# A change to a kernel

A Trainium2 kernel in Tile for eight cores. Each change is traced through the code before it is run; then its result is given, and at the end why.

## The inputs

From the reference program:

~~~python
D_MODEL = 1024
BATCH = 1
SEQ = 512
DEPTH = 1
MIX_WIDTH = 512
RG_BLOCKS = 8
RG_BLOCK = MIX_WIDTH // RG_BLOCKS
RG_C = 8.0
CONV_WIDTH = 4
SB_HEADS = 8
SB_HEAD_DIM = MIX_WIDTH // SB_HEADS
Q_BLOCK = 128
HG_HEADS = 4
HG_KEY_DIM = MIX_WIDTH // HG_HEADS
HG_VAL_DIM = MIX_WIDTH // HG_HEADS
HG_CHUNK = 64
D_FF = 4 * D_MODEL
N_BRANCH = 3
N_NORMS = 4
EPS = 1e-6
LB_FLOOR = 1e-30
IN_WIDTHS = (MIX_WIDTH,) * 8 + (D_MODEL,) * 3
D_IN = 8 * MIX_WIDTH + 3 * D_MODEL
kernel_name = "hybrid_rglru_stickbreak_hgrn2_trunk"
_drawn_inputs = setup_float32
def setup_float32(seed: int = 0) -> dict:
    key = jax.random.key(0)
    ks = jax.random.split(key, 20)
    f32 = jnp.float32
    nrm = lambda k, s: jax.random.normal(k, s, f32)
    x = nrm(ks[0], (BATCH, SEQ, D_MODEL))
    ln_gains = 1.0 + 0.02 * nrm(ks[1], (DEPTH, N_NORMS, D_MODEL))
    w_in = nrm(ks[2], (DEPTH, D_MODEL, D_IN)) * D_MODEL ** -0.5
    conv_w = nrm(ks[3], (DEPTH, CONV_WIDTH, MIX_WIDTH)) * CONV_WIDTH ** -0.5
    conv_b = 0.01 * nrm(ks[4], (DEPTH, MIX_WIDTH))
    rg_w_a = nrm(ks[5], (DEPTH, RG_BLOCKS, RG_BLOCK, RG_BLOCK)) * RG_BLOCK ** -0.5
    rg_b_a = 0.01 * nrm(ks[6], (DEPTH, MIX_WIDTH))
    rg_w_x = nrm(ks[7], (DEPTH, RG_BLOCKS, RG_BLOCK, RG_BLOCK)) * RG_BLOCK ** -0.5
    rg_b_x = 0.01 * nrm(ks[8], (DEPTH, MIX_WIDTH))
    u = jax.random.uniform(ks[9], (DEPTH, MIX_WIDTH), f32, minval=0.9, maxval=0.999)
    p = u ** (1.0 / RG_C)
    rg_lambda = jnp.log(p) - jnp.log1p(-p)
    lb_logits = 0.1 * nrm(ks[10], (DEPTH, MIX_WIDTH))
    hgrn_norm = 1.0 + 0.02 * nrm(ks[11], (DEPTH, HG_VAL_DIM))
    w_branch = nrm(ks[12], (DEPTH, N_BRANCH, MIX_WIDTH, D_MODEL)) * MIX_WIDTH ** -0.5
    w_out = nrm(ks[13], (DEPTH, D_MODEL, D_MODEL)) * D_MODEL ** -0.5
    w_up = nrm(ks[14], (DEPTH, D_MODEL, D_FF)) * D_MODEL ** -0.5
    w_down = nrm(ks[15], (DEPTH, D_FF, D_MODEL)) * D_FF ** -0.5
    return {"x": x, "ln_gains": ln_gains, "w_in": w_in, "conv_w": conv_w, "conv_b": conv_b,
            "rg_w_a": rg_w_a, "rg_b_a": rg_b_a, "rg_w_x": rg_w_x, "rg_b_x": rg_b_x,
            "rg_lambda": rg_lambda, "lb_logits": lb_logits, "hgrn_norm": hgrn_norm,
            "w_branch": w_branch, "w_out": w_out, "w_up": w_up, "w_down": w_down}
def setup_float32(seed=0):
    import zlib
    import numpy as np
    out = dict(_drawn_inputs(seed))
    spreads = {}
    factors = {}
    for name, (base, spread) in spreads.items():
        noise = np.random.default_rng([zlib.crc32(name.encode()), seed]).standard_normal(out[name].shape)
        drawn = base * np.exp(spread * noise) if base else spread * noise
        out[name] = __import__('jax').numpy.asarray(drawn.astype(out[name].dtype))
    for name, factor in factors.items():
        out[name] = (out[name] * factor).astype(out[name].dtype)
    return out
def setup_inputs():
    return {k: jnp.asarray(v).astype(jnp.bfloat16) for k, v in setup_float32(0).items()}
~~~

## The kernel

This version passes the check below. Lines that stand in the diff are not repeated here, as marked.

~~~python
import math
from concourse import mybir
import concourse.bass as bass
from concourse.masks import make_identity
bf = mybir.dt.bfloat16
f32 = mybir.dt.float32
AF = mybir.ActivationFunctionType
ALU = mybir.AluOpType
G8 = [list(range(8))]
ALLC = ("core_a", "core_b", "hbm")
def input_shard_spec():
    return {
        "w_up": (None, None, ALLC),
        "w_down": (None, ALLC, None),
        "conv_w": (None, None, ALLC),
        "conv_b": (None, ALLC),
        "rg_w_a": (None, ALLC, None, None),
        "rg_w_x": (None, ALLC, None, None),
        "rg_b_a": (None, ALLC),
        "rg_b_x": (None, ALLC),
        "rg_lambda": (None, ALLC),
        "hgrn_norm": (None, "hbm"),
    }
def kernel(tc, ins, outs):
    nc = tc.nc
    out = outs[0]
    ds = bass.ds
    V, S, P, T = nc.vector, nc.scalar, nc.gpsimd, nc.tensor
    x = ins["x"][0]
    w_in = ins["w_in"][0]
    with tc.sbuf_pool(name="sb", bufs=1) as sb, tc.psum_pool(name="ps", bufs=6) as pp, \
            tc.psum_pool(name="acc", bufs=1) as pa, \
            tc.manual_schedule(engines={mybir.EngineType.PE, mybir.EngineType.Activation, mybir.EngineType.Pool}):
        def ps(shape, dt=f32):
            return pp.tile(shape, dt, name="bank")
# ... lines 36 to 42 stand in the diff
        win = sb.tile([128, 8, 1024], bf, name="win", tag="big16")
        head = pid // 2
        def wload(eng, c0, n, off):
            eng.dma_start(out=win[:, :, c0:c0 + n],
                          in_=w_in[:, ds(off, n)].rearrange("(k p) n -> p k n", p=128))
        g0 = sb.tile([128, 8], bf, name="g0")
        cw = sb.tile([64, 4], bf, name="cw")
        cb = sb.tile([128, 1], bf, name="cb")
        bax = sb.tile([128, 1], bf, name="bax")
# ... lines 52 to 59 stand in the diff
        wload(nc.sync, 384, 64, pid * 64 + 512)
        wload(nc.sync, 448, 64, pid * 64 + 1024)
        wload(nc.sync, 512, 64, pid * 64)
        wload(nc.sync, 576, 64, pid * 64 + 3584)
        wload(nc.sync, 640, 384, pid * 384 + 4096)
        with nc.allow_non_contiguous_dma(reason="small per-channel vectors"):
            nc.sync.dma_start(out=cw[:], in_=ins["conv_w"][0].rearrange("k p -> p k"))
            for h in range(2):
                nc.sync.dma_start(out=cb[h * 64:(h + 1) * 64, :], in_=ins["conv_b"][0].rearrange("(p o) -> p o", o=1))
            nc.sync.dma_start(out=bax[0:64, :], in_=ins["rg_b_a"][0].rearrange("(p o) -> p o", o=1))
            nc.sync.dma_start(out=bax[64:128, :], in_=ins["rg_b_x"][0].rearrange("(p o) -> p o", o=1))
            nc.sync.dma_start(out=hgn[64:128, :], in_=ins["hgrn_norm"][0].rearrange("(p o) -> p o", o=1))
        nc.sync.dma_start(out=wax[:, 0:64], in_=ins["rg_w_a"][0, 0])
        nc.sync.dma_start(out=wax[:, 64:128], in_=ins["rg_w_x"][0, 0])
        wb = sb.tile([128, 3, 4, 1024], bf, name="wb", tag="big24")
        for br in range(3):
            nc.sync.dma_start(out=wb[:, br], in_=ins["w_branch"][0, br].rearrange("(j p) n -> p j n", p=128))
# ... lines 77 to 87 stand in the diff
        nc.sync.dma_start(out=wd[:], in_=ins["w_down"][0].rearrange("(k p) n -> p k n", p=128))
        zerom = sb.tile([128, 512], bf, name="zerom")
        V.memset(zerom[:], 0.0)
        nhalf = sb.tile([128, 1], f32, name="nhalf")
        P.memset(nhalf[:], -0.5)
        ident = sb.tile([128, 128], bf, name="ident")
        make_identity(nc, ident[:])
        negm = sb.tile([128, 128], bf, name="negm")
        P.affine_select(out=negm[:], in_=zerom[:, 0:128], pattern=[[-1, 128]], compare_op=ALU.is_gt, fill=-1e30,
                        base=0, channel_multiplier=1)
        onesm = sb.tile([128, 128], bf, name="onesm")
        V.memset(onesm[:], 1.0)
        masks = sb.tile([128, 6, 128], bf, name="masks")
        V.memset(masks[:, 1:6, :], 0.0)
        A3 = sb.tile([128, 4, 128], bf, name="A3")
        V.memset(A3[:], 0.0)
        epst = sb.tile([128, 1], f32, name="epst")
        V.memset(epst[:], 1e-6)
        warm = ps([128, 512])
        for _ in range(22):
            T.matmul(warm[:], zerom[:, 0:128], zerom[:], start=True, stop=True)
        dsg = sb.tile([128, 1], f32, name="dsg")
        S.activation(out=dsg[:], in_=zerom[:, 0:1], func=AF.Exp)
        g0f = sb.tile([128, 8], f32, name="g0f")
        V.tensor_copy(out=g0f[:], in_=g0[:])
        hT = sb.tile([128, 8, 512], bf, name="hT", tag="big8")
        fps = ps([128, 512])
        qps = ps([128, 512])
        vi = sb.tile([128, 4, 128], bf, name="vi")
        vps = ps([128, 4, 128])
        def stats(b):
            junk = sb.tile([128, 1024], bf, name="junk", bufs=2)
            ssq = sb.tile([128, 1], f32, name=f"ssq{b}")
            S.activation(out=junk[:], in_=xb[b][:], func=AF.Square, accum_out=ssq[:])
            ms = sb.tile([128, 1], f32, name=f"ms{b}")
            V.tensor_scalar(out=ms[:], in0=ssq[:], scalar1=1.0 / 1024, scalar2=1e-6, op0=ALU.mult, op1=ALU.add)
            inv = sb.tile([128, 1], f32, name=f"inv{b}")
            P.tensor_tensor(out=inv[:], in0=ms[:], in1=nhalf[:], op=ALU.pow)
            return inv
        invs = [stats(b) for b in range(4)]
        def norm_block(b):
            xs = sb.tile([128, 1024], bf, name="xs", bufs=2)
            V.tensor_scalar(out=xs[:], in0=xb[b][:], scalar1=invs[b][:], scalar2=None, op0=ALU.mult)
            tp = ps([128, 8, 128], bf)
            for k in range(8):
                T.transpose(tp[:, k, :], xs[:, k * 128:(k + 1) * 128], ident[:])
            if b == 1:
                for k in range(8):
                    S.activation(out=hT[:, k, b * 128:(b + 1) * 128], in_=tp[:, k, :], func=AF.Copy,
                                 scale=g0f[:, k:k + 1])
            else:
                V.tensor_tensor(out=hT[:, :, b * 128:(b + 1) * 128], in0=tp[:],
                                in1=g0f[:, :, None].to_broadcast([128, 8, 128]), op=ALU.mult)
        def fq(b, pst, c0):
            t = slice(b * 128, (b + 1) * 128)
            for k in range(8):
                T.matmul(pst[:, t], win[:, k, c0:c0 + 128], hT[:, k, t], start=(k == 0), stop=(k == 7))
        def vv(b):
            t = slice(b * 128, (b + 1) * 128)
            for k in range(8):
                T.matmul(vps[:, b, :], hT[:, k, t], win[:, k, 256:384], start=(k == 0), stop=(k == 7))
        def proj(c0):
            p_ = ps([128, 512])
            for k in range(8):
                T.matmul(p_[:], win[:, k, c0:c0 + 128], hT[:, k, :], start=(k == 0), stop=(k == 7))
            return p_
        norm_block(0)
        norm_block(1)
        fq(0, fps, 0)
        norm_block(2)
        fq(1, fps, 0)
        fq(0, qps, 128)
        norm_block(3)
        fq(1, qps, 128)
        fq(2, fps, 0)
        fq(2, qps, 128)
        vv(0)
        vv(1)
        fq(3, fps, 0)
        fq(3, qps, 128)
        vv(2)
        vv(3)
        lamf = sb.tile([64, 1], f32, name="lamf")
        V.tensor_copy(out=lamf[:], in_=lam[:])
        la = sb.tile([64, 1], f32, name="la")
        S.activation(out=la[:], in_=lamf[:], func=AF.Abs)
        S.activation(out=la[:], in_=la[:], func=AF.Exp, scale=-1.0)
        S.activation(out=la[:], in_=la[:], func=AF.Ln, bias=1.0)
        P.tensor_copy(out=masks[:, 0, :], in_=ident[:])
        for i in range(5):
            m = 1 << i
            v = masks[:, 1 + i, :].rearrange("p (n two m) -> p n two m", two=2, m=m)[:, :, 1, :]
            o = onesm[:].rearrange("p (n two m) -> p n two m", two=2, m=m)[:, :, 1, :]
            n = 128 // (2 * m)
            P.affine_select(out=v, in_=o, pattern=[[-2 * m, n], [0, m]], compare_op=ALU.is_ge, fill=0.0,
                            base=0, channel_multiplier=1)
            P.affine_select(out=v, in_=v, pattern=[[2 * m, n], [0, m]], compare_op=ALU.is_gt, fill=0.0,
                            base=m, channel_multiplier=-1)
        sf = sb.tile([128, 512], f32, name="sf")
        S.activation(out=sf[:], in_=fps[:], func=AF.Sigmoid)
        kk = sb.tile([128, 512], bf, name="kk")
        S.activation(out=kk[:], in_=fps[:], func=AF.Sigmoid, scale=-1.0)
        sq = sb.tile([128, 512], bf, name="sq")
        S.activation(out=sq[:], in_=qps[:], func=AF.Sigmoid)
        S.copy(out=vi[:], in_=vps[:])
        E = sb.tile([128, 512], f32, name="E1")
        V.tensor_scalar(out=E[:], in0=sf[:], scalar1=1e-30, scalar2=None, op0=ALU.add)
        qq = sb.tile([128, 512], bf, name="qq")
        V.tensor_tensor(out=qq[:], in0=qps[:], in1=sq[:], op=ALU.mult)
        Qr = sb.tile([128, 512], f32, name="Qr")
        V.tensor_tensor(out=Qr[:], in0=qq[:], in1=E[:], op=ALU.mult)
        Kr = sb.tile([128, 512], f32, name="Kr")
        P.tensor_copy(out=Kr[:], in_=kk[:])
        qkps = proj(384)
        rgps = proj(512)
        Lt = {}
        def level(m):
            nonlocal E
            L = sb.tile([128, 512], bf, name=f"L{m}")
            Lv = L[:].rearrange("p (n two m) -> p n two m", two=2, m=m)
            Qv = Qr[:].rearrange("p (n two m) -> p n two m", two=2, m=m)
            Kv = Kr[:].rearrange("p (n two m) -> p n two m", two=2, m=m)
            P.tensor_copy(out=Lv[:, :, 0, :], in_=Kv[:, :, 0, :])
            S.copy(out=Lv[:, :, 1, :], in_=Qv[:, :, 1, :])
            Lt[m] = L
            if m < 256:
                n = 512 // (2 * m)
                Ev = E[:].rearrange("p (n two) -> p n two", two=2)
                P.tensor_tensor(out=Kv[:, :, 0, :], in0=Kv[:, :, 0, :],
                                in1=Ev[:, :, 1:2].to_broadcast([128, n, m]), op=ALU.mult)
                V.tensor_tensor(out=Qv[:, :, 1, :], in0=Qv[:, :, 1, :],
                                in1=Ev[:, :, 0:1].to_broadcast([128, n, m]), op=ALU.mult)
# ... lines 220 to 242 stand in the diff
        for k in range(4):
            V.tensor_scalar(out=dg[:, k, :].rearrange("p (h f) -> p h f", h=2),
                            in0=ident[0:64, 0:64][:, None, :].to_broadcast([64, 2, 64]), scalar1=cwf[:, k:k + 1],
                            scalar2=None, op0=ALU.mult)
        cbf = sb.tile([128, 1], f32, name="cbf")
        V.tensor_copy(out=cbf[:], in_=cb[:])
        baxf = sb.tile([128, 1], f32, name="baxf")
        V.tensor_copy(out=baxf[:], in_=bax[:])
        lm = sb.tile([64, 1], f32, name="lm")
        V.tensor_scalar(out=lm[:], in0=lamf[:], scalar1=-1.0, scalar2=0.0, op0=ALU.mult, op1=ALU.max)
        chalf = sb.tile([64, 1], f32, name="chalf")
# ... lines 254 to 259 stand in the diff
            for tb, off in parts:
                n = 128 * (tb + 1)
                T.matmul(zp[:, off:off + n], qT[:, tb * 128:(tb + 1) * 128], kT[:, 0:n], start=True, stop=True,
# ... lines 263 to 314 stand in the diff
            T.matmul(ops[:, tblk * 128:(tblk + 1) * 128], vi[:, sblk, 64:128], A[:, col:col + 128],
                     start=False, stop=True, skip_group_check=True)
        def scores(lt, rt):
            sc = ps([128, 4, 128])
            for b in range(4):
                t = slice(b * 128, (b + 1) * 128)
                T.matmul(sc[:, b, :], lt[:, t], rt[:, t], start=True, stop=True)
            return sc
        def masked(i, sc):
            A = sb.tile([128, 512], bf, name="A", bufs=4)
            V.tensor_tensor(out=A[:].rearrange("p (b t) -> p b t", b=4), in0=sc[:],
                            in1=masks[:, i:i + 1, :].to_broadcast([128, 4, 128]), op=ALU.mult)
            return A
        def av4(A):
            for b in range(4):
# ... lines 330 to 343 stand in the diff
        order = [(3, s) for s in range(4)] + [(2, s) for s in range(3)] + [(0, 0)] + [(1, s) for s in range(2)]
        where = {p: i for i, p in enumerate(order)}
        for lo, hi in ((0, 8), (8, 10)):
            wtp = ps([128, hi - lo, 128], bf)
            for i in range(lo, hi):
# ... lines 349 to 514 stand in the diff
~~~

## The check

Each version is built for the chip and then run in the instruction-level simulator with its race detector on. The run must end, and the outputs must be finite and agree with the reference within bounds. A version can fail by a data race, a semaphore race, a deadlock, NaN or inf, wrong values, a read of memory that it has not written, or a refusal by the build. The simulator fills memory that was never written with NaN and refuses most reads of bytes that still belong to an earlier tile. Tile gives a tile its slot at its first write; tiles of one tag take their slots in the order in which the code first writes them, while other ready work may be reordered; a deadlock over slots is found when the kernel is built.

## Change 1, to the kernel above

~~~diff
--- before.py
+++ after.py
@@ -36,7 +36,7 @@
         xb = [sb.tile([128, 1024], bf, name=f"xin{b}") for b in range(4)]
         lam = sb.tile([64, 1], bf, name="lam")
         with nc.allow_non_contiguous_dma(reason="small per-channel vectors"):
-            nc.scalar.dma_start(out=lam[:], in_=ins["rg_lambda"][0].rearrange("(p o) -> p o", o=1))
+            nc.gpsimd.dma_start(out=lam[:], in_=ins["rg_lambda"][0].rearrange("(p o) -> p o", o=1))
         for b in range(4):
             nc.sync.dma_start(out=xb[b][:], in_=x[b * 128:(b + 1) * 128, :])
         pid = nc.partition_id()
@@ -52,8 +52,8 @@
         hgn = sb.tile([128, 1], bf, name="hgn")
         wax = sb.tile([64, 128], bf, name="wax")
         with nc.allow_non_contiguous_dma(reason="small per-channel vectors"):
-            nc.scalar.dma_start(out=g0[:], in_=ins["ln_gains"][0, 0].rearrange("(k p) -> p k", p=128))
-        wload(nc.scalar, 0, 128, head * 128 + 2560)
+            nc.gpsimd.dma_start(out=g0[:], in_=ins["ln_gains"][0, 0].rearrange("(k p) -> p k", p=128))
+        wload(nc.sync, 0, 128, head * 128 + 2560)
         wload(nc.sync, 128, 128, head * 128 + 2048)
         wload(nc.sync, 256, 64, pid * 64 + 1536)
         wload(nc.sync, 320, 64, pid * 64 + 3072)
@@ -77,11 +77,15 @@
         wo = sb.tile([128, 8, 1024], bf, name="wo")
         nc.sync.dma_start(out=wo[:], in_=ins["w_out"][0].rearrange("(k p) n -> p k n", p=128))
         xo = sb.tile([128, 512], bf, name="xo")
-        gb = sb.tile([128, 3, 512], bf, name="gb")
+        gb = sb.tile([128, 2, 512], bf, name="gb")
         for h in range(2):
             nc.sync.dma_start(out=xo[h * 64:(h + 1) * 64, :], in_=x[ds(pid * 64, 64), h * 512:(h + 1) * 512])
             nc.sync.dma_start(out=gb[h * 64:(h + 1) * 64],
-                              in_=ins["ln_gains"][0, 1:4, h * 512:(h + 1) * 512][None].to_broadcast([64, 3, 512]))
+                              in_=ins["ln_gains"][0, 1:3, h * 512:(h + 1) * 512][None].to_broadcast([64, 2, 512]))
+        g3 = sb.tile([128, 256], bf, name="g3")
+        for q in range(4):
+            nc.sync.dma_start(out=g3[q * 32:(q + 1) * 32],
+                              in_=ins["ln_gains"][0, 3:4, q * 256:(q + 1) * 256].to_broadcast([32, 256]))
         wu = sb.tile([128, 8, 512], bf, name="wu")
         nc.sync.dma_start(out=wu[:], in_=ins["w_up"][0].rearrange("(k p) n -> p k n", p=128))
         wd = sb.tile([128, 4, 1024], bf, name="wd")
@@ -220,23 +224,28 @@
                 E2 = sb.tile([128, n], f32, name=f"E{2 * m}")
                 V.tensor_tensor(out=E2[:], in0=Ev[:, :, 0], in1=Ev[:, :, 1], op=ALU.mult)
                 E = E2
-        y = sb.tile([64, 4, 512], bf, name="y")
+        yab = sb.tile([64, 2, 512], bf, name="yab")
+        yog = sb.tile([64, 2, 512], bf, name="yog")
         gt = sb.tile([128, 3, 512], bf, name="gt")
+        gr = sb.tile([128, 8, 3, 64], bf, name="gr")
+        yabr = sb.tile([64, 8, 2, 64], bf, name="yabr")
+        yogr = sb.tile([64, 8, 2, 64], bf, name="yogr")
+        coll = tc.collective(replica_groups=G8, shared_outs=[gr[:], yabr[:], yogr[:]], sems=3, stream="a")
+        cc = coll.__enter__()
+        def a2a(i, dst, src):
+            inc = cc.remote_dma_broadcast_einops(dst[:], src[:].rearrange("p c (s f) -> p c s f", s=8),
+                                                 remote_sem=cc.sems[i], rearrange="R p c S f -> S p R c f")
+            cc.wait_inc(cc.sems[i], inc, acquire=[dst[:]])
         qT = sb.tile([64, 512], bf, name="qT")
         kT = sb.tile([64, 512], bf, name="kT")
         S.activation(out=qT[:], in_=qkps[0:64, :], func=AF.Copy, scale=0.125)
+        level(1)
         S.copy(out=kT[:], in_=qkps[64:128, :])
-        level(1)
-        gp0 = proj(640)
-        xr = sb.tile([64, 515], bf, name="xr")
-        V.memset(xr[:, 0:3], 0.0)
-        S.copy(out=xr[:, 3:515], in_=rgps[0:64, :])
-        sg = sb.tile([128, 512], bf, name="sg")
-        S.activation(out=sg[64:128, :], in_=rgps[64:128, :], func=AF.Sigmoid)
-        hgnf = sb.tile([128, 1], f32, name="hgnf")
-        V.tensor_copy(out=hgnf[64:128, :], in_=hgn[64:128, :])
-        V.scalar_tensor_tensor(out=y[:, 3, :], in0=rgps[64:128, :], scalar=hgnf[64:128, :], in1=sg[64:128, :],
-                               op0=ALU.mult, op1=ALU.mult)
+        nones = sb.tile([64, 1], f32, name="nones")
+        V.memset(nones[:], -1.0)
+        gsc = sb.tile([128, 1], f32, name="gsc")
+        V.memset(gsc[0:64, :], 1.0)
+        V.tensor_copy(out=gsc[64:128, :], in_=hgn[64:128, :])
         cwf = sb.tile([64, 4], f32, name="cwf")
         V.tensor_copy(out=cwf[:], in_=cw[:])
         dg = sb.tile([64, 4, 128], bf, name="dg")
@@ -254,6 +263,9 @@
         V.tensor_scalar(out=chalf[:], in0=lm[:], scalar1=la[:], scalar2=-4.0, op0=ALU.add, op1=ALU.mult)
         chunks = [(512, [(3, 0)]), (512, [(2, 0), (0, 384)]), (256, [(1, 0)])]
         wts = {}
+        prs = {tb: sb.tile([128, 128 * (tb + 1) + 1], bf, name=f"pr{tb}") for tb in range(4)}
+        for tb in range(4):
+            V.memset(prs[tb][:, 128 * (tb + 1):], 1.0)
         def attn_z(ci):
             w, parts = chunks[ci]
             zp = ps([128, w])
@@ -263,52 +275,64 @@
                          skip_group_check=True)
                 T.matmul(zp[:, off + n - 128:off + n], ident[:], negm[:], start=False, stop=True,
                          skip_group_check=True)
+            return zp
+        def attn_w(ci, zp):
+            w, parts = chunks[ci]
             keep = sb.tile([128, w], f32, name=f"keep{ci}", tag=f"keep{ci}")
             S.activation(out=keep[:], in_=zp[:], func=AF.Sigmoid, scale=-1.0)
             sz = sb.tile([128, w], bf, name=f"sz{ci}")
             S.activation(out=sz[:], in_=zp[:], func=AF.Sigmoid)
             for tb, off in parts:
                 n = 128 * (tb + 1)
-                pr = sb.tile([128, n + 1], bf, name=f"pr{tb}")
-                P.memset(pr[:, n:n + 1], 1.0)
                 kv = keep[:, off:off + n][:, ::-1]
-                V.tensor_tensor_scan(out=pr[:, 0:n][:, ::-1], data0=kv, data1=kv, initial=1.0,
+                V.tensor_tensor_scan(out=prs[tb][:, 0:n][:, ::-1], data0=kv, data1=kv, initial=1.0,
                                      op0=ALU.mult, op1=ALU.min)
                 wt = sb.tile([128, n], bf, name=f"wt{tb}")
-                V.tensor_tensor(out=wt[:], in0=sz[:, off:off + n], in1=pr[:, 1:n + 1], op=ALU.mult)
+                V.tensor_tensor(out=wt[:], in0=sz[:, off:off + n], in1=prs[tb][:, 1:n + 1], op=ALU.mult)
                 wts[tb] = wt
-        attn_z(0)
-        S.activation(out=gt[:, 0, :], in_=gp0[:], func=AF.Sigmoid)
+        z0 = attn_z(0)
+        z1 = attn_z(1)
+        z2 = attn_z(2)
         level(2)
+        xr = sb.tile([128, 515], bf, name="xr")
+        V.memset(xr[:, 0:3], 0.0)
+        S.activation(out=xr[:, 3:515], in_=rgps[:], func=AF.Copy, scale=gsc[:])
+        attn_w(0, z0)
+        level(4)
+        sg = sb.tile([128, 512], bf, name="sg")
+        S.activation(out=sg[64:128, :], in_=rgps[64:128, :], func=AF.Sigmoid)
+        attn_w(1, z1)
+        level(8)
+        attn_w(2, z2)
         cps = ps([128, 512])
         for k in range(4):
-            T.matmul(cps[:], dg[:, k, :], xr[:, k:k + 512], start=(k == 0), stop=(k == 3))
+            T.matmul(cps[:], dg[:, k, :], xr[0:64, k:k + 512], start=(k == 0), stop=(k == 3))
+        level(16)
         xc = sb.tile([128, 512], bf, name="xc")
         S.activation(out=xc[:], in_=cps[:], func=AF.Identity, bias=cbf[:])
-        attn_z(1)
-        gp1 = proj(768)
+        gp0 = proj(640)
         rps = ps([128, 512])
         T.matmul(rps[:], wax[:], xc[0:64, :], start=True, stop=True)
-        level(4)
+        level(32)
         ri = sb.tile([128, 512], f32, name="ri", tag="sf")
         S.activation(out=ri[:], in_=rps[:], func=AF.Sigmoid, bias=baxf[:])
         th = sb.tile([64, 512], f32, name="th")
         S.activation(out=th[:], in_=ri[0:64, :], func=AF.Tanh, scale=chalf[:])
-        attn_z(2)
         nth = sb.tile([64, 512], f32, name="nth")
         V.tensor_scalar(out=nth[:], in0=th[:], scalar1=-1.0, scalar2=0.0, op0=ALU.mult, op1=ALU.max)
-        rec = sb.tile([64, 512], f32, name="rec", tag="E1")
-        V.tensor_scalar(out=rec[:], in0=nth[:], scalar1=1.0, scalar2=None, op0=ALU.add)
-        V.reciprocal(out=rec[:], in_=rec[:])
+        den = sb.tile([64, 512], f32, name="den", tag="E1")
+        V.tensor_scalar(out=den[:], in0=nth[:], scalar1=1.0, scalar2=None, op0=ALU.add)
+        level(64)
+        S.activation(out=gt[:, 0, :], in_=gp0[:], func=AF.Sigmoid)
+        level(128)
+        level(256)
+        rec = sb.tile([64, 512], f32, name="rec")
+        P.tensor_tensor(out=rec[:], in0=den[:], in1=nones[:].to_broadcast([64, 512]), op=ALU.pow)
         a = sb.tile([64, 512], f32, name="a")
         V.scalar_tensor_tensor(out=a[:], in0=th[:], scalar=1.0, in1=rec[:], op0=ALU.add, op1=ALU.mult)
         ix = sb.tile([64, 512], f32, name="ix")
         P.tensor_tensor(out=ix[:], in0=ri[64:128, :], in1=xc[64:128, :], op=ALU.mult)
-        ixr = sb.tile([64, 512], f32, name="ixr")
-        P.tensor_tensor(out=ixr[:], in0=ix[:], in1=rec[:], op=ALU.mult)
-        level(8)
-        S.activation(out=gt[:, 1, :], in_=gp1[:], func=AF.Sigmoid)
-        level(16)
+        P.tensor_tensor(out=yog[:, 1, :], in0=xr[64:128, 3:515], in1=sg[64:128, :], op=ALU.mult)
         ops = pa.tile([64, 512], f32, name="ops")
         T.matmul(ops[:], zerom[:, 0:64], zerom[:], start=True, stop=True, skip_group_check=True)
         def av(A, col, sblk, tblk):
@@ -330,14 +354,9 @@
                 av(A, b * 128, b, b)
         A0 = masked(0, scores(kk, qq))
         A1 = masked(1, scores(Lt[1], Lt[1]))
-        gp2 = proj(896)
-        S.activation(out=gt[:, 2, :], in_=gp2[:], func=AF.Sigmoid)
-        av4(A0)
-        av4(A1)
-        A0 = masked(2, scores(Lt[2], Lt[2]))
-        A1 = masked(3, scores(Lt[4], Lt[4]))
-        level(32)
-        level(64)
+        gp1 = proj(768)
+        S.activation(out=gt[:, 1, :], in_=gp1[:], func=AF.Sigmoid)
+        A2 = masked(2, scores(Lt[2], Lt[2]))
         av4(A0)
         av4(A1)
         wT = sb.tile([128, 10, 128], bf, name="wT")
@@ -349,166 +368,217 @@
                 tb, s_ = order[i]
                 T.transpose(wtp[:, i - lo, :], wts[tb][:, s_ * 128:(s_ + 1) * 128], ident[:])
             S.copy(out=wT[:, lo:hi, :], in_=wtp[:])
+        gp2 = proj(896)
+        S.activation(out=gt[:, 2, :], in_=gp2[:], func=AF.Sigmoid)
         sqn = sb.tile([64, 512], f32, name="sqn", tag="keep0")
         S.activation(out=sqn[:], in_=nth[:], func=AF.Sqrt)
         mu = sb.tile([64, 512], f32, name="mu", tag="keep1")
-        V.scalar_tensor_tensor(out=mu[:], in0=sqn[:], scalar=2.0, in1=ixr[:], op0=ALU.mult, op1=ALU.mult)
+        V.scalar_tensor_tensor(out=mu[:], in0=sqn[:], scalar=2.0, in1=rec[:], op0=ALU.mult, op1=ALU.mult)
+        V.tensor_tensor(out=mu[:], in0=mu[:], in1=ix[:], op=ALU.mult)
         V.tensor_copy(out=mu[:, 0:1], in_=ix[:, 0:1])
-        V.tensor_tensor_scan(out=y[:, 0, :], data0=a[:], data1=mu[:], initial=0.0, op0=ALU.mult, op1=ALU.add)
-        A0 = masked(4, scores(Lt[8], Lt[8]))
-        A1 = masked(5, scores(Lt[16], Lt[16]))
-        level(128)
-        level(256)
+        V.tensor_tensor_scan(out=yab[:, 0, :], data0=a[:], data1=mu[:], initial=0.0, op0=ALU.mult, op1=ALU.add)
         ybp = pa.tile([64, 512], f32, name="ybp")
         for tb in range(4):
             for s_ in range(tb + 1):
                 T.matmul(ybp[:, tb * 128:(tb + 1) * 128], vi[:, s_, 0:64], wT[:, where[(tb, s_)], :],
                          start=(s_ == 0), stop=(s_ == tb))
-        S.copy(out=y[:, 1, :], in_=ybp[:])
-        av4(A0)
-        av4(A1)
+        S.copy(out=yab[:, 1, :], in_=ybp[:])
+        a2a(0, gr, gt)
+        a2a(1, yabr, yab)
+        A3m = masked(3, scores(Lt[4], Lt[4]))
+        av4(A2)
+        A4 = masked(4, scores(Lt[8], Lt[8]))
+        av4(A3m)
+        A5 = masked(5, scores(Lt[16], Lt[16]))
+        av4(A4)
         sc = scores(Lt[32], Lt[32])
         S.copy(out=A3[0:32, :, 32:64], in_=sc[0:32, :, 32:64])
         S.copy(out=A3[64:96, :, 96:128], in_=sc[64:96, :, 96:128])
         sc = scores(Lt[64], Lt[64])
         S.copy(out=A3[0:64, :, 64:128], in_=sc[0:64, :, 64:128])
+        av4(A5)
         sc = ps([128, 2, 128])
         for j in range(2):
             T.matmul(sc[:, j, :], Lt[128][:, 2 * j * 128:(2 * j + 1) * 128],
                      Lt[128][:, (2 * j + 1) * 128:(2 * j + 2) * 128], start=True, stop=True)
-        A0 = sb.tile([128, 512], bf, name="A", bufs=4)
-        S.copy(out=A0[:, 0:256], in_=sc[:].rearrange("p b t -> p (b t)"))
+        A6 = sb.tile([128, 512], bf, name="A", bufs=4)
+        S.copy(out=A6[:, 0:256], in_=sc[:].rearrange("p b t -> p (b t)"))
         sc = ps([128, 2, 256])
         for j in range(2):
             T.matmul(sc[:, j, :], Lt[256][:, j * 128:(j + 1) * 128], Lt[256][:, 256:512], start=True, stop=True)
-        A1 = sb.tile([128, 512], bf, name="A", bufs=4)
-        V.tensor_copy(out=A1[:], in_=sc[:].rearrange("p b t -> p (b t)"))
+        A7 = sb.tile([128, 512], bf, name="A", bufs=4)
+        S.copy(out=A7[:], in_=sc[:].rearrange("p b t -> p (b t)"))
         av4(A3[:].rearrange("p b t -> p (b t)"))
-        av(A0, 0, 0, 1)
-        av(A0, 128, 2, 3)
+        av(A6, 0, 0, 1)
+        av(A6, 128, 2, 3)
         for j in range(2):
             for tb in range(2):
-                av(A1, j * 256 + tb * 128, j, 2 + tb)
-        V.tensor_copy(out=y[:, 2, :], in_=ops[:])
-        gr = sb.tile([128, 8, 3, 64], bf, name="gr")
-        with tc.collective(replica_groups=G8, shared_outs=[gr[:]], sems=1, stream="a") as cc:
-            (rcv,) = cc.sems
-            inc = cc.remote_dma_broadcast_einops(gr[:], gt[:].rearrange("p c (s f) -> p c s f", s=8), remote_sem=rcv,
-                                                 rearrange="R p c S f -> S p R c f")
-            cc.wait_inc(rcv, inc, acquire=[gr[:]])
-        yr = sb.tile([64, 8, 4, 64], bf, name="yr")
-        with tc.collective(replica_groups=G8, shared_outs=[yr[:]], sems=1, stream="a") as cc:
-            (rcv,) = cc.sems
-            inc = cc.remote_dma_broadcast_einops(yr[:], y[:].rearrange("p c (s f) -> p c s f", s=8), remote_sem=rcv,
-                                                 rearrange="R p c S f -> S p R c f")
-            cc.wait_inc(rcv, inc, acquire=[yr[:]])
-        yK = sb.tile([128, 4, 4, 64], bf, name="yK")
-        yrv = yr[:].rearrange("p (j two) c f -> p j two c f", two=2)
-        V.tensor_copy(out=yK[0:64], in_=yrv[:, :, 0])
-        V.tensor_copy(out=yK[64:128], in_=yrv[:, :, 1])
-        osq = sb.tile([128, 4, 64], bf, name="osq")
-        V.tensor_tensor(out=osq[:], in0=yK[:, :, 2, :], in1=yK[:, :, 2, :], op=ALU.mult)
-        nps = ps([128, 256])
-        T.matmul(nps[:], onesm[:], osq[:].rearrange("p j f -> p (j f)"), start=True, stop=True)
-        rin = sb.tile([128, 256], f32, name="rin")
-        S.activation(out=rin[:], in_=nps[:], func=AF.Sqrt, scale=1.0 / 128, bias=epst[:])
-        V.reciprocal(out=rin[:], in_=rin[:])
-        og = sb.tile([128, 4, 64], f32, name="og")
-        V.tensor_tensor(out=og[:], in0=yK[:, :, 2, :], in1=yK[:, :, 3, :], op=ALU.mult)
-        yc = sb.tile([128, 4, 64], bf, name="yc")
-        V.tensor_tensor(out=yc[:], in0=og[:], in1=rin[:].rearrange("p (j f) -> p j f", j=4), op=ALU.mult)
+                av(A7, j * 256 + tb * 128, j, 2 + tb)
+        S.copy(out=yog[:, 0, 0:256], in_=ops[:, 0:256])
+        V.tensor_copy(out=yog[:, 0, 256:512], in_=ops[:, 256:512])
+        a2a(2, yogr, yog)
+        coll.__exit__(None, None, None)
         pair = sb.tile([128, 128], f32, name="pair")
         P.memset(pair[:], 0.0)
         for o in (0, 64, -64):
             P.affine_select(out=pair[:], in_=pair[:], pattern=[[-1, 128]], compare_op=ALU.not_equal, fill=1.0,
                             base=o, channel_multiplier=1)
+        quad = sb.tile([128, 128], f32, name="quad")
+        P.memset(quad[:], 0.0)
+        for o in (0, 32, -32, 64, -64, 96, -96):
+            P.affine_select(out=quad[:], in_=quad[:], pattern=[[-1, 128]], compare_op=ALU.not_equal, fill=1.0,
+                            base=o, channel_multiplier=1)
+        st = sb.tile([128, 4], f32, name="st")
+        def jk(w=512):
+            t_ = sb.tile([128, 512], bf, name="jk", tag="junk", bufs=2)
+            return t_[:, 0:w]
+        S.activation(out=jk(), in_=xo[:], func=AF.Square, accum_out=st[:, 3:4])
+        yK = sb.tile([128, 2, 4, 64], bf, name="yK")
+        yK2 = sb.tile([128, 2, 4, 64], bf, name="yK2")
+        for r_, k_ in ((yabr, yK), (yogr, yK2)):
+            rv = r_[:].rearrange("p (j two) c f -> p two c j f", two=2)
+            V.tensor_copy(out=k_[0:64], in_=rv[:, 0])
+            V.tensor_copy(out=k_[64:128], in_=rv[:, 1])
         grv = gr[:].rearrange("p r c f -> p (r c) f")
         mg = sb.tile([128, 8, 64], f32, name="mg", tag="Qr")
         mT = sb.tile([128, 8, 64], bf, name="mT")
         tt = sb.tile([128, 8, 64], f32, name="tt", tag="Kr")
-        for br in range(3):
+        def branch(br, rhs):
             bp = ps([128, 8, 64])
             for c in range(8):
                 for j in range(4):
-                    rhs = yc[:, j, :] if br == 2 else yK[:, j, br, :]
-                    T.matmul(bp[:, c, :], wb[:, br, j, c * 128:(c + 1) * 128], rhs, start=(j == 0), stop=(j == 3))
-            gsl = grv[:, br * 8:(br + 1) * 8, :]
-            if br == 0:
-                V.tensor_tensor(out=mg[:], in0=bp[:], in1=gsl, op=ALU.mult)
-            else:
-                V.tensor_tensor(out=tt[:], in0=bp[:], in1=gsl, op=ALU.mult)
-                V.tensor_tensor(out=(mg if br == 1 else mT)[:], in0=mg[:], in1=tt[:], op=ALU.add)
+                    T.matmul(bp[:, c, :], wb[:, br, j, c * 128:(c + 1) * 128], rhs[:, j, :],
+                             start=(j == 0), stop=(j == 3))
+            return bp
+        bpa = branch(0, yK[:, 0])
+        V.tensor_tensor(out=mg[:], in0=bpa[:], in1=grv[:, 0:8, :], op=ALU.mult)
+        bpb = branch(1, yK[:, 1])
+        osq = sb.tile([128, 4, 64], bf, name="osq")
+        V.tensor_tensor(out=osq[:], in0=yK2[:, 0], in1=yK2[:, 0], op=ALU.mult)
+        nps = ps([128, 256])
+        T.matmul(nps[:], onesm[:], osq[:].rearrange("p j f -> p (j f)"), start=True, stop=True)
+        rin = sb.tile([128, 256], f32, name="rin")
+        S.activation(out=rin[:], in_=nps[:], func=AF.Identity, scale=1.0 / 128, bias=epst[:])
+        P.tensor_tensor(out=rin[:], in0=rin[:], in1=nhalf[:].to_broadcast([128, 256]), op=ALU.pow)
+        og = sb.tile([128, 4, 64], f32, name="og")
+        V.tensor_tensor(out=og[:], in0=yK2[:, 0], in1=yK2[:, 1], op=ALU.mult)
+        yc = sb.tile([128, 4, 64], bf, name="yc")
+        V.tensor_tensor(out=yc[:], in0=og[:], in1=rin[:].rearrange("p (j f) -> p j f", j=4), op=ALU.mult)
+        V.tensor_tensor(out=tt[:], in0=bpb[:], in1=grv[:, 8:16, :], op=ALU.mult)
+        P.tensor_tensor(out=mg[:], in0=mg[:], in1=tt[:], op=ALU.add)
+        bpc = branch(2, yc)
+        tt2 = sb.tile([128, 8, 64], f32, name="tt2", tag="sf")
+        for i in range(2):
+            cs = slice(i * 4, i * 4 + 4)
+            V.tensor_tensor(out=tt2[:, cs], in0=bpc[:, cs], in1=grv[:, 16 + i * 4:20 + i * 4, :], op=ALU.mult)
+            V.tensor_tensor(out=mT[:, cs], in0=mg[:, cs], in1=tt2[:, cs], op=ALU.add)
         op_ = ps([128, 512])
         for c in range(8):
             for h in range(2):
                 T.matmul(op_[h * 64:(h + 1) * 64, :], mT[:, c, :], wo[:, c, h * 512:(h + 1) * 512],
                          start=(c == 0), stop=(c == 7))
-        def rnorm(src, tag):
-            jk = sb.tile([128, 512], bf, name="jk")
-            s1 = sb.tile([128, 1], f32, name=f"s1{tag}")
-            S.activation(out=jk[:], in_=src, func=AF.Square, accum_out=s1[:])
-            p1 = ps([128, 1])
-            T.matmul(p1[:], pair[:], s1[:], start=True, stop=True)
-            r = sb.tile([128, 1], f32, name=f"r{tag}")
-            S.activation(out=r[:], in_=p1[:], func=AF.Sqrt, scale=1.0 / 1024, bias=epst[:])
-            V.reciprocal(out=r[:], in_=r[:])
-            return r
-        r1 = rnorm(op_[:], "a")
+        og1 = sb.tile([128, 512], f32, name="og1", tag="th")
+        V.tensor_tensor(out=og1[:], in0=op_[:], in1=gb[:, 0, :], op=ALU.mult)
+        S.activation(out=jk(), in_=op_[:], func=AF.Square, accum_out=st[:, 0:1])
+        S.activation(out=jk(), in_=og1[:], func=AF.Square, accum_out=st[:, 1:2])
+        V.scalar_tensor_tensor(out=jk(), in0=og1[:], scalar=2.0, in1=xo[:], op0=ALU.mult, op1=ALU.mult,
+                               accum_out=st[:, 2:3])
+        stp = ps([128, 4])
+        T.matmul(stp[:], pair[:], st[:], start=True, stop=True)
+        r1 = sb.tile([128, 1], f32, name="r1")
+        S.activation(out=r1[:], in_=stp[:, 0:1], func=AF.Sqrt, scale=1.0 / 1024, bias=epst[:])
+        V.reciprocal(out=r1[:], in_=r1[:])
+        n2 = sb.tile([128, 1], f32, name="n2")
+        stc = sb.tile([128, 4], f32, name="stc")
+        V.tensor_copy(out=stc[:], in_=stp[:])
+        V.scalar_tensor_tensor(out=n2[:], in0=stc[:, 1:2], scalar=r1[:], in1=stc[:, 2:3], op0=ALU.mult, op1=ALU.add)
+        V.scalar_tensor_tensor(out=n2[:], in0=n2[:], scalar=r1[:], in1=stc[:, 3:4], op0=ALU.mult, op1=ALU.add)
+        r2 = sb.tile([128, 1], f32, name="r2")
+        V.tensor_scalar(out=n2[:], in0=n2[:], scalar1=0.0, scalar2=None, op0=ALU.max)
+        S.activation(out=r2[:], in_=n2[:], func=AF.Sqrt, scale=1.0 / 1024, bias=epst[:])
         x1 = sb.tile([128, 512], f32, name="x1")
-        V.scalar_tensor_tensor(out=x1[:], in0=op_[:], scalar=r1[:], in1=gb[:, 0, :], op0=ALU.mult, op1=ALU.mult)
-        V.tensor_tensor(out=x1[:], in0=x1[:], in1=xo[:], op=ALU.add)
-        r2 = rnorm(x1[:], "b")
+        V.scalar_tensor_tensor(out=x1[:], in0=og1[:], scalar=r1[:], in1=xo[:], op0=ALU.mult, op1=ALU.add)
+        V.reciprocal(out=r2[:], in_=r2[:])
         h2 = sb.tile([128, 512], bf, name="h2")
-        V.scalar_tensor_tensor(out=h2[:], in0=x1[:], scalar=r2[:], in1=gb[:, 1, :], op0=ALU.mult, op1=ALU.mult)
-        tp = ps([128, 4, 2, 64], bf)
+        h2T = [sb.tile([128, 2, 2, 64], bf, name=f"h2T{i}") for i in range(2)]
+        ha = [sb.tile([128, 8, 4, 64], bf, name=f"ha{i}") for i in range(2)]
+        with tc.collective(replica_groups=G8, shared_outs=[t_[:] for t_ in ha], sems=2, stream="b") as cc:
+            for i in range(2):
+                cs = slice(i * 256, (i + 1) * 256)
+                V.scalar_tensor_tensor(out=h2[:, cs], in0=x1[:, cs], scalar=r2[:], in1=gb[:, 1, cs], op0=ALU.mult,
+                                       op1=ALU.mult)
+                tp = ps([128, 2, 2, 64], bf)
+                for c in range(2):
+                    T.transpose(tp[:, c].rearrange("p h f -> p (h f)"),
+                                h2[:, (2 * i + c) * 128:(2 * i + c + 1) * 128], ident[:])
+                S.copy(out=h2T[i][:].rearrange("p h c f -> p c h f"), in_=tp[:])
+                inc = cc.remote_dma_broadcast_einops(ha[i][:], h2T[i][:].rearrange("p h c f -> p (h c) f"),
+                                                     remote_sem=cc.sems[i], repeat="R p k f -> S p R k f")
+                cc.wait_inc(cc.sems[i], inc, acquire=[ha[i][:]])
+        u = sb.tile([128, 4, 512], bf, name="u")
+        ups = [ps([128, 512]) for _ in range(4)]
+        for i in range(2):
+            for c in range(4):
+                for j in range(4):
+                    k = (j // 2) * 4 + 2 * i + j % 2
+                    T.matmul(ups[c][:].rearrange("p (r f) -> p r f", r=8), wu[:, k, c * 128:(c + 1) * 128],
+                             ha[i][:, :, j, :], start=(i == 0 and j == 0), stop=(i == 1 and j == 3))
         for c in range(4):
-            T.transpose(tp[:, c].rearrange("p h f -> p (h f)"), h2[:, c * 128:(c + 1) * 128], ident[:])
-        h2T = sb.tile([128, 2, 4, 64], bf, name="h2T")
-        V.tensor_copy(out=h2T[:].rearrange("p h c f -> p c h f"), in_=tp[:])
-        ha = sb.tile([128, 8, 8, 64], bf, name="ha")
-        with tc.collective(replica_groups=G8, shared_outs=[ha[:]], sems=1, stream="a") as cc:
-            (rcv,) = cc.sems
-            inc = cc.remote_dma_broadcast_einops(ha[:], h2T[:].rearrange("p h c f -> p (h c) f"), remote_sem=rcv,
-                                                 repeat="R p k f -> S p R k f")
-            cc.wait_inc(rcv, inc, acquire=[ha[:]])
-        u = sb.tile([128, 4, 512], bf, name="u")
-        for c in range(4):
-            up = ps([128, 512])
-            for k in range(8):
-                T.matmul(up[:].rearrange("p (r f) -> p r f", r=8), wu[:, k, c * 128:(c + 1) * 128], ha[:, :, k, :],
-                         start=(k == 0), stop=(k == 7))
             rl = sb.tile([128, 512], bf, name="rl", bufs=2)
-            S.activation(out=rl[:], in_=up[:], func=AF.Relu)
+            S.activation(out=rl[:], in_=ups[c][:], func=AF.Relu)
             V.tensor_tensor(out=u[:, c, :], in0=rl[:], in1=rl[:], op=ALU.mult)
-        dd = sb.tile([128, 8, 512], bf, name="dd", tag="big8")
-        for s in range(8):
-            dp = ps([128, 512])
-            for c in range(4):
-                for h in range(2):
-                    T.matmul(dp[h * 64:(h + 1) * 64, :], u[:, c, s * 64:(s + 1) * 64], wd[:, c, h * 512:(h + 1) * 512],
-                             start=(c == 0), stop=(c == 3))
-            if s % 2:
-                V.tensor_copy(out=dd[:, s, :], in_=dp[:])
-            else:
-                S.copy(out=dd[:, s, :], in_=dp[:])
-        dr = sb.tile([128, 8, 512], bf, name="dr", tag="big16")
-        with tc.collective(replica_groups=G8, shared_outs=[dr[:]], sems=1, stream="a") as cc:
-            (rcv,) = cc.sems
-            inc = cc.remote_dma_broadcast_einops(dr[:], dd[:], remote_sem=rcv, rearrange="R p S f -> S p R f")
-            cc.wait_inc(rcv, inc, acquire=[dr[:]])
-        mp = ps([128, 512])
-        for r in range(8):
-            T.matmul(mp[:], ident[:], dr[:, r, :], start=(r == 0), stop=(r == 7))
-        r3 = rnorm(mp[:], "c")
-        yo = sb.tile([128, 512], bf, name="yo")
-        yt = sb.tile([128, 512], f32, name="yt", tag="sf")
-        V.scalar_tensor_tensor(out=yt[:], in0=mp[:], scalar=r3[:], in1=gb[:, 2, :], op0=ALU.mult, op1=ALU.mult)
-        V.tensor_tensor(out=yo[:], in0=yt[:], in1=x1[:], op=ALU.add)
-        yall = sb.tile([128, 8, 512], bf, name="yall", tag="big24")
-        with tc.collective(replica_groups=G8, shared_outs=[yall[:]], sems=1, stream="a") as cc:
-            (rcv,) = cc.sems
-            inc = cc.remote_dma_broadcast_einops(yall[:], yo[:], remote_sem=rcv, repeat="R p f -> S p R f")
-            cc.wait_inc(rcv, inc, acquire=[yall[:]])
-        for h in range(2):
-            (nc.sync if h == 0 else nc.scalar).dma_start(
-                out=out[0].rearrange("(r f) (h c) -> h f r c", r=8, h=2)[h], in_=yall[h * 64:(h + 1) * 64])
+        x1q = [sb.tile([128, 256], f32, name=f"x1q{i}") for i in range(2)]
+        for hf in range(2):
+            for q in range(4):
+                P.tensor_copy(out=x1q[hf][q * 32:(q + 1) * 32, :],
+                              in_=x1[(q // 2) * 64 + hf * 32:(q // 2) * 64 + hf * 32 + 32,
+                                     (q % 2) * 256:(q % 2) * 256 + 256])
+        dd_ = sb.tile([128, 2, 8, 256], bf, name="dd", tag="big8")
+        dd = [dd_[:, i] for i in range(2)]
+        dr_ = sb.tile([128, 2, 8, 256], bf, name="dr", tag="big16")
+        dr = [dr_[:, i] for i in range(2)]
+        yo = [sb.tile([128, 256], bf, name=f"yo{i}") for i in range(2)]
+        yall_ = sb.tile([128, 2, 8, 256], bf, name="yall", tag="big24")
+        yall = [yall_[:, i] for i in range(2)]
+        with tc.collective(replica_groups=G8, shared_outs=[dr_[:], yall_[:]], sems=4, stream="c") as cc:
+            for hf in range(2):
+                for s2 in range(4):
+                    dp = ps([128, 2, 256])
+                    for si in range(2):
+                        s_ = s2 * 2 + si
+                        for c in range(4):
+                            for q in range(4):
+                                T.matmul(dp[q * 32:(q + 1) * 32, si, :],
+                                         u[:, c, s_ * 64 + hf * 32:s_ * 64 + hf * 32 + 32],
+                                         wd[:, c, q * 256:(q + 1) * 256], start=(c == 0), stop=(c == 3),
+                                         tile_position=(0, q * 32))
+                    if s2 % 2:
+                        V.tensor_copy(out=dd[hf][:, 2 * s2:2 * s2 + 2, :], in_=dp[:])
+                    else:
+                        S.copy(out=dd[hf][:, 2 * s2:2 * s2 + 2, :], in_=dp[:])
+                inc = cc.remote_dma_broadcast_einops(dr[hf], dd[hf], remote_sem=cc.sems[hf],
+                                                     rearrange="R p S f -> S p R f")
+                cc.wait_inc(cc.sems[hf], inc, acquire=[dr[hf]])
+            for hf in range(2):
+                mp = ps([128, 256])
+                for r in range(8):
+                    T.matmul(mp[:], ident[:], dr[hf][:, r, :], start=(r == 0), stop=(r == 7))
+                s3 = sb.tile([128, 1], f32, name=f"s3{hf}")
+                S.activation(out=jk(256), in_=mp[:], func=AF.Square, accum_out=s3[:])
+                yt = sb.tile([128, 256], f32, name=f"yt{hf}")
+                V.tensor_tensor(out=yt[:], in0=mp[:], in1=g3[:], op=ALU.mult)
+                p3 = ps([128, 1])
+                T.matmul(p3[:], quad[:], s3[:], start=True, stop=True)
+                r3 = sb.tile([128, 1], f32, name=f"r3{hf}")
+                S.activation(out=r3[:], in_=p3[:], func=AF.Sqrt, scale=1.0 / 1024, bias=epst[:])
+                V.reciprocal(out=r3[:], in_=r3[:])
+                V.scalar_tensor_tensor(out=yo[hf][:], in0=yt[:], scalar=r3[:], in1=x1q[hf][:], op0=ALU.mult,
+                                       op1=ALU.add)
+                inc = cc.remote_dma_broadcast_einops(yall[hf], yo[hf][:], remote_sem=cc.sems[2 + hf],
+                                                     repeat="R p f -> S p R f")
+                cc.wait_inc(cc.sems[2 + hf], inc, acquire=[yall[hf]])
+        for hf in range(2):
+            for q in range(4):
+                nc.sync.dma_start(
+                    out=out[0].rearrange("(r h f) (q c) -> h q f r c", r=8, h=2, q=4)[hf, q],
+                    in_=yall[hf][q * 32:(q + 1) * 32])
~~~

### Trace

1. The hunks, in order.
 - `lam` and `g0` loads move to `nc.gpsimd`; the first `wload` moves to `nc.sync`.
 - `gb` shrinks to 2 gains and `g3` [128,256] is new.
 - `y` splits into `yab` and `yog`. One collective (stream "a", 3 sems) serves `gr`, `yabr`, `yogr`. `nones` and `gsc` are new.
 - `prs` is preallocated. `attn_z` splits into `attn_z` and `attn_w`, and all levels move earlier. `xr` has 128 partitions; `den` takes tag E1 and `rec` its own.
 - The A tiles are reordered and `ixr` is removed. `ybp`, a2a calls 0 to 2, `pair`, `quad`, `st`, `yK` and `yK2` follow.
 - The norm is rewritten with `og1` and `n2`. `ha` is split in two (stream "b"); `dd`, `dr`, `yall` are halved (stream "c", 4 sems); the output uses 8 DMAs.

2. Moved loads. Plain bf16 copies are legal on the Pool queue (the Trainium skill lists plain copies there). `wload(nc.sync, 0, 128, head * 128 + 2560)` fills columns 0:128 as before. `g3[q*32:(q+1)*32]` for q=0..3 fills 128 partitions with gain 3, columns q*256.

3. PSUM slots: does the 6-slot "bank" order lock up? At `z2` the live banks are `rgps`, `z0`, `z1`, `z2`, which is four; `cps` is fifth. `gp0` takes the sixth, and `rps` needs a freed bank. The `qkps` readers are the `qT` and `kT` writes, before the z matmuls. `rgps` is read by `xr` and `sg`, `z0` by `attn_w(0)`; on ScalarE all precede `xc`. PE waits for `xr`, whose ScalarE write reads `gsc` and `rgps` only. No cycle. Later, four `ups` are held while nothing else allocates, then Relu frees them. `ops` and `ybp` take the other two banks.

4. Tag "A", 4 slots: A0, A1, A2, A3m fill them. A4 needs A0, whose `av4(A0)` stands before `a2a(0, gr, gt)`; A5 needs A1, already issued; A6 needs A2, whose `av4(A2)` precedes A4's scores; A7 needs A3m, whose `av4(A3m)` precedes A5's scores. Each release is earlier in PE order. A6 writes only 0:256, and only columns 0 and 128 blocks are read.

5. Other reused tags. `den` (E1) follows `level(1)`, the last reader of the first E. `ri` and `tt2` share "sf"; `ri`'s readers `th` and `ix` precede. `og1` takes `th`'s slot after `nth` and `a`. `mg` and `tt` follow `level(256)`. `jk` shares "junk" with bufs=2 and is never read. `dr_`, `yall_`, `dd_` follow `win`, `wb`, `hT`, whose last PE reads are `gp2`, `bpc` and `gp2`.

6. Attention. `prs[tb][:, 128*(tb+1):]` is one column set to 1.0; the scan writes 0:n and `wt` reads 1:n+1, so tb=0 reads 1:129 of 129 columns, tb=3 reads 1:513 of 513. In `z1`, the start at column 384 clears the bank's bits, but the (2,0) pair has already accumulated its `negm`; the earlier data remain.

7. Recurrence. `rec` = den^-1 with den ≥ 1, finite. `mu` = 2·sqn·rec·ix, the same product as with `ixr`. `yog[:,1]` reads `xr[64:128]` and `sg[64:128]`, both SBUF, so Pool is allowed; `xr` carries `rgps`·hgn through `gsc`. Rows 0:64 have scale 1.0, and `cps` uses `xr[0:64]`.

8. Collective "a". Can increments of one transfer meet another's wait? `cc.sems[i]` is distinct for i=0,1,2, each with its own `inc` and `acquire=[dst[:]]`. If Pool blocks on wait 0, does anything needed by a2a(1) or a2a(2) sit behind it on Pool? `yab` comes from the scan and `S.copy`; `yog` from `ops` and Pool work issued before. `pair` and `quad` come after and are not needed. No cycle, and every core runs the same order.

9. Merge. `rv` gives p two c j f, so `yK[64:128]` holds odd ranks, c then j; `yK[:, 0]` is [128,4,64]. `yK2` has c=0 as o and c=1 as gate. `rin` = (nps/128+eps)^-0.5. Each VectorE product has one PSUM input at most.

10. Norms. With `pair` summing rows p and p±64: n2 = r1²Σog1² + r1·2Σog1·xo + Σxo², which is Σx1². `st` columns 0, 1, 3 come from ScalarE, column 2 from the `accum_out` of `scalar_tensor_tensor`. The Trainium skill speaks of accumulator outputs on VectorE without giving this op's reduction; the cross term it carries is meant as a sum. `max` 0 keeps the square root real.

11. Stream "b". For i=1, j=3: k = 4+2+1 = 7; `h2T` holds (h=1, c=1), feature 512+384, block 7. For i=0, j=2: k=4. All eight blocks occur once. Start is at i=0, j=0 only; each `ups` has its own bank.

12. Stream "c". Do four q groups in one bank destroy each other? Their outputs start at partitions 0, 32, 64, 96, one quadrant each; the Trainium skill's PSUM page says a first matmul clears only its bank × quadrants, and `tile_position=(0, q*32)` matches the output start. si=1 starts after si=0 has ended. Tokens s*64+hf*32+f and columns q*256 agree with `g3`, `x1q` (q=3: rows 64+hf*32, columns 256) and the output view. dr[0] and dr[1] are disjoint, and four sems are used once each.

13. Space, bytes per partition.
 - Weights: big16 16384, big24 24576, wo 16384, wu and wd 16384, xin 8192, big8 8192: 90112.
 - Constants, vi, junk, xs, wax: 4352+1024+8192+256 → 103936.
 - sf, kk/sq/qq, E1, later E's, Qr/Kr: 13344; nine L: 9216 → 126496.
 - xo, gb, g3, y and gate tiles: 3584+14336 → 144416.
 - qT/kT, xr, sg/dg, keep, sz, pr, wt, xc: 2048+1056+2048+5120+2560+2688+2560+1024 → 163520.
 - th/nth/rec/a/ix, A, wT, pair/quad: 10240+4096+2560+1024 → 181440.
 - yK's, mT, osq/rin/og/yc, x1, h2, h2T, ha, u, rl: 2048+1024+3072+2048+1024+1024+8192+4096+2048 → 206016.
 - x1q, yo, yt 5120; about 40 small tiles at 32 bytes, 1280 → 212416.

 Against about 212,800 that leaves about 400 bytes: tight, but inside.

14. Weighing. No cycle, unwritten read or shared semaphore was found, and the index arithmetic agrees. The riskiest new access is the remote write into `yall_` and `dr_` over `wb` and `win`; the `shared_outs=[dr_[:], yall_[:]]` line, together with the last PE reads standing earlier, closes it. The narrow space margin is the main remaining doubt. The forecast is a pass.

Verdict before the run: it passes the check (chance of passing: 77 in 100).

### Result

The version passed the check.

## Why change 1 passed

A near version deadlocked:

~~~text
concourse.bass_interp.DeadlockException: Deadlock detected!
Tile jk2_820 (needed by I-970, InstTensorScalarPtr from kernel.py::477) is waiting for a slot of tag 'junk' of pool 'sb' (bufs=2); all of that tag's slots are held by jk0_818, jk1_819.
If the tiles on a line above must be live at the same time, raise bufs= for their tag or give some of them another tag.
Core 0, ins I-972, InstMatmult from kernel.py::480 deadlocked waiting for instruction I-970, InstTensorScalarPtr from kernel.py::477 to complete in instruction I-972
Core 0, ins I-974, InstActivation from kernel.py::482 deadlocked waiting for instruction I-972, InstMatmult from kernel.py::480 to complete in instruction I-974
[cut]
~~~

From that version to this one (the hunks that bear on the fault; 4 others are left out):

~~~diff
--- before.py
+++ after.py
@@ -426,6 +430,8 @@
                             base=o, channel_multiplier=1)
         st = sb.tile([128, 4], f32, name="st")
-        jk = [sb.tile([128, 512], bf, name=f"jk{i}", tag="junk", bufs=2) for i in range(4)]
-        S.activation(out=jk[3][:], in_=xo[:], func=AF.Square, accum_out=st[:, 3:4])
+        def jk(w=512):
+            t_ = sb.tile([128, 512], bf, name="jk", tag="junk", bufs=2)
+            return t_[:, 0:w]
+        S.activation(out=jk(), in_=xo[:], func=AF.Square, accum_out=st[:, 3:4])
         yK = sb.tile([128, 2, 4, 64], bf, name="yK")
         yK2 = sb.tile([128, 2, 4, 64], bf, name="yK2")
@@ -473,7 +480,7 @@
         og1 = sb.tile([128, 512], f32, name="og1", tag="th")
         V.tensor_tensor(out=og1[:], in0=op_[:], in1=gb[:, 0, :], op=ALU.mult)
-        S.activation(out=jk[0][:], in_=op_[:], func=AF.Square, accum_out=st[:, 0:1])
-        S.activation(out=jk[1][:], in_=og1[:], func=AF.Square, accum_out=st[:, 1:2])
-        V.scalar_tensor_tensor(out=jk[2][:], in0=og1[:], scalar=2.0, in1=xo[:], op0=ALU.mult, op1=ALU.mult,
+        S.activation(out=jk(), in_=op_[:], func=AF.Square, accum_out=st[:, 0:1])
+        S.activation(out=jk(), in_=og1[:], func=AF.Square, accum_out=st[:, 1:2])
+        V.scalar_tensor_tensor(out=jk(), in0=og1[:], scalar=2.0, in1=xo[:], op0=ALU.mult, op1=ALU.mult,
                                accum_out=st[:, 2:3])
         stp = ps([128, 4])
@@ -558,5 +565,5 @@
                     T.matmul(mp[:], ident[:], dr[hf][:, r, :], start=(r == 0), stop=(r == 7))
                 s3 = sb.tile([128, 1], f32, name=f"s3{hf}")
-                S.activation(out=jk[hf][:, 0:256], in_=mp[:], func=AF.Square, accum_out=s3[:])
+                S.activation(out=jk(256), in_=mp[:], func=AF.Square, accum_out=s3[:])
                 yt = sb.tile([128, 256], f32, name=f"yt{hf}")
                 V.tensor_tensor(out=yt[:], in0=mp[:], in1=g3[:], op=ALU.mult)
~~~

The place that could most easily have broken is tag `junk`, with `bufs=2`. Every tile of that tag is write-only scratch, so what matters is how long a tile stays live, not its data.

In this version `def jk(w=512)` makes a new tile at each call. Each tile has a single write, so its slot frees when that instruction ends and the next call can take it.

The near version made four named tiles up front. `jk[0]` and `jk[1]` were written at the two Squares of `op_` and `og1`, and again much later by `jk[hf][:, 0:256]` in the last loop. Together they would therefore hold both slots until that loop.

The message shows this: `jk2_820`, needed by I-970 (the `scalar_tensor_tensor` into `jk[2]`), waits while `jk0_818, jk1_819` hold every slot. The later writes need `mp`, which follows `st[:, 2:3]`, the very output of I-970. I-972, the matmul at line 480, three lines below I-970, is `T.matmul(stp[:], pair[:], st[:], ...)`; it then waits for it, and I-974 waits for I-972.

The rule comes from the message: a tile keeps its slot while it must still be live. `jk[3]`, written once, is not among the holders.

On a chip. No chip run of this version is shown, and a pass in the simulator leaves that open.

The trace in hindsight. The forecast was right. Step 5 came closest to the deciding point, with "is never read", but that does not close the risk: the near version's `jk` tiles were not read either, and they deadlocked. What closes it is one fresh tile per call, which no step states. Step 14 named `yall_` and `dr_` instead.

The space sum of step 13 recounts to 212416 with exactly 40 small tiles, and the run settles that doubt: the version fits. The run does not settle the `accum_out` reduction that step 10 took as "meant as a sum": `n2` reaches the output only through `r2`, a factor per token of `h2`, and after the squared Relu and `wd` the norm by `r3` divides that factor out again, up to the epsilon, so the outputs would hardly show a wrong cross term. Step 8's "If Pool blocks on wait 0" was a needless guess, since `wait_inc` by default holds no engine.

To carry over. When scratch tiles share a tag with few slots, list each tile's last write as well as its first: a handle reused much later holds its slot throughout, and if all of that tag's slots are held so and those later writes depend on an instruction waiting for a slot of the tag, the build deadlocks.
